# A change to a kernel

A Trainium2 kernel in raw Bass. Each change is traced through the code before it is run; then its result is given, and at the end why.

## The inputs

From the reference program:

~~~python
D_MODEL = 1024
BATCH = 1
SEQ = 256
DEPTH = 1
DEC_BATCH = 8
DEC_SEQ = 4
PAST_LEN = 256
PAGE_SIZE = 128
HEAD_DIM = 64
N_MIXERS = 4
MIX_W = D_MODEL
GROUP_W = MIX_W // N_MIXERS
H_A = GROUP_W // HEAD_DIM
H_B = GROUP_W // HEAD_DIM
H_C = GROUP_W // HEAD_DIM
H_D = GROUP_W // HEAD_DIM
LORA_W = 64
LORA_A = 64
LORA_G = 128
A_PROJ = 3 * GROUP_W + LORA_W + LORA_A + LORA_G
B_PROJ = 3 * GROUP_W + H_B
C_PROJ = 2 * GROUP_W
D_PROJ = 3 * GROUP_W
IN_W = A_PROJ + B_PROJ + C_PROJ + D_PROJ
IN_SPLITS = (A_PROJ, A_PROJ + B_PROJ, A_PROJ + B_PROJ + C_PROJ)
CHUNK = 128
Q_BLOCK = 128
DIL_PATTERNS = ((128, 1), (512, 4), (2048, 16))
DIL_MAX_WINDOW = 2048
N_MEM = 256
CA_HEADS = 4
CA_HEAD_DIM = D_MODEL // CA_HEADS
CA_W = CA_HEADS * CA_HEAD_DIM
PEER_HEADS = 8
PEER_DK = 256
N_KEYS = 128
N_EXPERTS = N_KEYS * N_KEYS
PEER_TOPK = 16
PEER_BLOCK = 128
FORGET_BIAS = 3.0
NORM_EPS = 1e-6
GN_EPS = 64e-5
NEG_INF = -1e30
kernel_name = "hybrid_rwkv7_fox_sgu_dilated_peer_step"
~~~

The reference program's inputs, by name, type and shape:

~~~text
x_prompt: float32 [1, 256, 1024]
x_sample: float32 [8, 4, 1024]
mem_prompt: float32 [1, 256, 1024]
state_a_wkv: float32 [1, 8, 4, 64, 64]
state_a_shift: float32 [1, 8, 1024]
cache_b_k: float32 [1, 20, 128, 4, 64]
cache_b_v: float32 [1, 20, 128, 4, 64]
cache_b_logf: float32 [1, 20, 128, 4]
cache_d_k: float32 [1, 8, 256, 4, 64]
cache_d_v: float32 [1, 8, 256, 4, 64]
cache_mem_k: float32 [1, 8, 256, 4, 256]
cache_mem_v: float32 [1, 8, 256, 4, 256]
page_table: int32 [8, 2]
norm_g: float32 [1, 3, 1024]
w_in: float32 [1, 1024, 3076]
b_f: float32 [1, 4]
a_mu: float32 [1, 1024]
a_w0: float32 [1, 256]
a_w2: float32 [1, 64, 256]
a_a0: float32 [1, 256]
a_a2: float32 [1, 64, 256]
a_g2: float32 [1, 128, 256]
a_kk: float32 [1, 256]
a_ka: float32 [1, 256]
a_rk: float32 [1, 4, 64]
a_lnw: float32 [1, 256]
a_lnb: float32 [1, 256]
c_lng: float32 [1, 256]
c_lnb: float32 [1, 256]
c_ws: float32 [1, 4, 128, 128]
c_bs: float32 [1, 4, 128]
out_g: float32 [1, 1024]
w_out: float32 [1, 1024, 1024]
ca_mem_g: float32 [1, 1024]
ca_wq: float32 [1, 1024, 1024]
ca_wk: float32 [1, 1024, 1024]
ca_wv: float32 [1, 1024, 1024]
ca_wo: float32 [1, 1024, 1024]
peer_wq: float32 [1, 1024, 2048]
peer_keys: float32 [1, 8, 2, 128, 128]
peer_u: float32 [1, 16384, 1024]
peer_v: float32 [1, 16384, 1024]
final_g: float32 [1024]
~~~

## The kernel

This version passes the check below. Parts that the changes do not touch are left out, as marked.

~~~python
from contextlib import ExitStack
import concourse.bass as bass
import numpy as np
from concourse import mybir
ALU = mybir.AluOpType
ACT = mybir.ActivationFunctionType
F32 = mybir.dt.float32
I32 = mybir.dt.int32
U32 = mybir.dt.uint32
X = mybir.AxisListType.X
P = 128
D = 1024
KC = D // P
T = 256
B, Q = 8, 4
TS = B * Q
N = T + TS
TILES = [(0, P), (P, P), (T, TS)]
HD = 64
PAST = 256
PAGE = 128
# ... lines 22 to 28 left out
BLOCKS = (
# ... lines 30 to 34 left out
    + [("w_out", 256 * i, 256, "T") for i in range(4)]
    + [("ca_wq", 256 * i, 256, "F") for i in range(4)]
    + [("ca_wo", 256 * i, 256, "T") for i in range(4)]
    + [("peer_wq", 256 * i, 256, "F") for i in range(8)]
# ... lines 39 to 44 stand in the diff
WCOLS = 260
BQ, BK, CU, DQ, DK = 8, 10, 12, 14, 16
# ... lines 47 to 49 left out
    for b, (name, c0, n, form) in enumerate(BLOCKS):
# ... lines 51 to 56 left out
UNITS, LAST = linear_units()
ADDS = ("w_out", "ca_wo")
# ... lines 59 to 99 left out
        mult = sum(((off >= 0) & (off <= w) & (off % d == 0)) * 1.0 for w, d in DIL)
# ... lines 101 to 112 left out
    where, at = {}, 0
# ... lines 114 to 125 left out
class Steps:
# ... lines 127 to 129 left out
    def sem(self, name):
        if name not in self.sems:
            self.sems[name] = self.new(name)
            self.order.setdefault(name, [])
        return self.sems[name]
    def inc(self, name, step=None):
        s = self.sem(name)
        self.order[name].append(step)
        return s, 1
    def at(self, name, step):
        s = self.sem(name)
        order = self.known.get(name)
        return s, 1 if order is None else order.index(step) + 1
    def now(self, name):
        return self.sem(name), len(self.order[name])
def sbuf_map(nc):
    m = {}
    at = [(nc.sbuf_base + 63) // 64 * 64]
    places = {}
    def put(name, *shape, dt=F32, rows=P):
        size = int(np.prod(shape)) * 4
        places[name] = at[0]
        m[name] = nc.alloc_sbuf_tensor_at(name, [rows, *shape], dt, offset=at[0])
        at[0] += (size + 63) // 64 * 64
        return m[name]
    put("const", CONST.shape[1])
    put("cols", NCOLS)
    put("xT", KC, N)
    put("W", RING, KC, WCOLS)
    put("YT", KC, N)
# ... lines 160 to 165 stand in the diff
    put("xm", 2, D)
    norms_end = at[0]
    at[0] = base
    put("hT", 18, N)
    put("hTok", 3, TW)
    at[0] = max(at[0], norms_end)
# ... lines 172 to 203 left out
    end, at[0] = at[0], mix
# ... lines 205 to 212 left out
    put("sg", 2, P)
    put("QB", 2, B, 2, 32)
    put("SS", 2, PAST + TS)
# ... lines 216 to 224 stand in the diff
    at[0] = mix2
    assert at[0] <= nc.sbuf_usable_end, at[0]
    at[0] = max(at[0], end)
    at[0] = base
# ... lines 229 to 232 left out
    peer = at[0]
# ... lines 234 to 243 left out
    at[0] = peer
# ... lines 245 to 267 left out
    at[0] = places["YT"]
    put("qPa", KC, N)
    at[0] = places["const"] + 4 * CONST_AT["m_ab"][0]
# ... lines 271 to 273 left out
def build(nc, io, steps_known=None):
    ctx = ExitStack()
    with ctx:
        S = Steps(lambda n: ctx.enter_context(nc.semaphore(n)), steps_known)
        M = sbuf_map(nc)
        PS = ctx.enter_context(nc.psum_tensor("ps", [P, 8, 512], F32))
# ... lines 280 to 282 left out
def program(nc, io, S, M, PS, block):
    inc, at, now = S.inc, S.at, S.now
    def cst(name, rows=P, cols=None):
        a, n = CONST_AT[name]
        return M["const"][0:rows, a:a + (cols or n)]
# ... lines 288 to 293 left out
    xT, W, YT, stat, stage = M["xT"], M["W"], M["YT"], M["stat"], M["stage"]
    hT, hTok = M["hT"], M["hTok"]
    ident = cst("ident")
    lw, aa, gg, kk, kp, bh, kh, t1, KR = (M[k] for k in ("lw", "aa", "gg", "kk", "kp", "bh", "kh", "t1", "KR"))
    dlt, lora = M["dlt"], M["lora"]
    Gc, Pp, Pi, t2 = (dlt[:, 2 * j:2 * j + 2, :] for j in range(4))
    TOK, WA, U0, U0n, YLT, Y0 = (M[k] for k in ("TOK", "WA", "U0", "U0n", "YLT", "Y0"))
# ... lines 301 to 310 stand in the diff
        + [s for h in range(1, 7) for s in (("lin", 33 + h), ("score", h))] + [("score", 7), ("peer", 0)])
    X1, XN, gr, hX, QX, MK, MV, MR, SCx, PTx, SSx, PTy, softx = (
        M[k] for k in ("X1", "XN", "gr", "hX", "QX", "MK", "MV", "MR", "SCx", "PTx", "SSx", "PTy", "softx"))
# ... lines 314 to 317 left out
    def x_of_block(b):
        return "xT" if b < 12 or 24 <= b < 28 or b >= 32 else "xmT" if b < 20 else "YT"
    def peer_tiles():
        return ((0, 0, 8), (1, 8, 8), (2, 16, 2))
    AUNITS = [(BQ, BK, TBV, 2, h, qb) for h in range(4) for qb in range(2)] \
        + [(DQ, DK, TDV, 6, h, qb) for h in range(4) for qb in range(2)]
    NA = len(AUNITS)
    SC, PT, LFU, lf, soft = (M[k] for k in ("SC", "PT", "LFU", "lf", "soft"))
    KTB, VB, KTD, VD, VL, QB, SS, PTs = (M[k] for k in ("KTB", "VB", "KTD", "VD", "VL", "QB", "SS", "PTs"))
# ... lines 327 to 342 left out
        return M[name][0:m].rearrange("p a b -> p (a b)")[:, 0:4 * m].rearrange("p (a b) -> p a b", a=4)
    XB, XV, XU = (M[k][0:TS].rearrange("p a b -> p (a b)").rearrange("p (b f) -> p b f", b=B)
# ... lines 345 to 350 stand in the diff
    @block.sync
    def _(sp):
        sp.dma_start(M["x"][:, 0, :], io["x_all"][0:P, :]).then_inc(S.sem("x0_in"), 16)
        sp.dma_start(M["cols"][:], io["cols"]).then_inc(S.sem("cols_in"), 16)
        sp.dma_start(M["const"][:], io["const"]).then_inc(S.sem("const_in"), 16)
        sp.dma_start(M["x"][:, 1, :], io["x_all"][P:T, :]).then_inc(S.sem("x1_in"), 16)
# ... lines 357 to 362 stand in the diff
                sp.wait_ge(S.sem("pe_lin"), LAST[b - RING])
            sp.dma_start(W[:, b % RING, :, 0:n], io[name].rearrange("(k p) n -> p k n", p=P)[:, :, c0:c0 + n])\
                .then_inc(S.sem(f"w{b % RING}_in"), 16)
# ... lines 366 to 370 left out
        sp.dma_start(M["shift"][:], io["shift"]).then_inc(S.sem("rwp_in"), 16)
        sp.dma_start(S0T[:], io["s0T"]).then_inc(S.sem("rwp_in"), 16)
        for a, n, name in ((0, GW, "c_lng"), (GW, GW, "c_lnb"), (2 * GW, 4, "b_f")):
            sp.dma_start(M["rows"][:, a:a + n], io[name].to_broadcast([P, n])).then_inc(S.sem("rows_in"), 16)
        for b in range(3, 20):
            load_block(b)
        sp.wait_ge(*at("act_lin", ("unit", LAST[11])))
        n_out = 0
        for name, src in (("o_bk", hT[:, BK:BK + 2, :]), ("o_dk", hT[:, DK:DK + 2, :]),
                          ("o_tok0", hTok[:, 0, :]), ("o_tok1", hTok[:, 1, :]), ("o_tok2", hTok[0:TS, 2, :])):
            sp.dma_start(io[name], src).then_inc(S.sem("out_sp"), 16)
# ... lines 382 to 388 left out
        sp.wait_ge(*at("dve_y", "a"))
# ... lines 390 to 396 stand in the diff
        sp.dma_start(io["o_lf"], lf[:]).then_inc(S.sem("out_sp"), 16)
        sp.wait_ge(*at("dve_sg", ("v", 2)))
        sp.dma_start(io["o_cv"], VL[0:TS, 2, :]).then_inc(S.sem("out_sp"), 16)
        for b in range(20, 23):
            load_block(b)
# ... lines 402 to 404 left out
        for t, (t0, m) in enumerate(TILES):
            sp.dma_start(X1[0:m, t, :], io["x_all"][t0:t0 + m, :]).then_inc(S.sem("X1_in"), 16)
        for r in range(3):
            sp.dma_start(gr[:, r, :], io["gains"][r:r + 1, :].to_broadcast([P, D])).then_inc(S.sem("gr_in"), 16)
# ... lines 409 to 412 left out
        for i in range(2 * B):
# ... lines 414 to 416 left out
            sp.dma_start(MR[:, i % 4, :], io["mk_s" if i < B else "mv_s"][i % B]).then_inc(S.sem(f"mr{i % 4}_in"), 16)
# ... lines 418 to 426 left out
        for t, (t0, m) in enumerate(TILES):
            sp.wait_ge(*at("dve_fin", ("y", t)))
            sp.dma_start(io["o_y"][t0:t0 + m, :], X1[0:m, t, :]).then_inc(S.sem("out_sp"), 16)
        sp.wait_ge(S.sem("out_sp"), 16 * (n_out + 8))
# ... lines 431 to 437 stand in the diff
                    pe.wait_ge(*at("dve_xT", npose[0] - 6))
                for j in range(4):
                    k = 4 * half + j
                    ins = tr(xpose_bank(npose[0])[:, j * P:j * P + m], src[0:m, k * P:(k + 1) * P], ident[0:m, 0:m])
                ins.then_inc(*inc(done, npose[0]))
                npose[0] += 1
        pe.wait_ge(S.sem("const_in"), 16)
# ... lines 445 to 472 stand in the diff
            ins.then_inc(*inc("pe_rw", "lora_w"))
# ... lines 474 to 480 left out
        def headsum(src, bank, step):
            for c in range(2):
# ... lines 483 to 492 stand in the diff
        def rw_tile(t):
            t0, m = TILES[t]
# ... lines 495 to 500 stand in the diff
                pe.wait_ge(*at("act_rw", ("y0", t - 1)))
            for j, src in enumerate((KR[:, :, 0, :], bh, kh, vT)):
# ... lines 503 to 505 left out
            ins.then_inc(*inc("pe_rw", ("tok", t)))
# ... lines 507 to 511 left out
            for i, par, c, h, ph in heads():
                ins = mm(PS[0:m, 2 + par, c * 2 * m:(c + 1) * 2 * m], bh[ph, c, t0:t0 + m],
                         KR[ph, c, 0:2, t0:t0 + m], start=True, stop=True)
            ins.then_inc(*inc("pe_rw", ("x1", t)))
            for i, par, c, h, ph in heads():
# ... lines 517 to 522 stand in the diff
                         bh[ph, c, t0:t0 + m], start=True, stop=True)
            ins.then_inc(*inc("pe_rw", ("x3", t)))
            def four(bank, lhs, rhs, step):
                for i in range(4):
# ... lines 527 to 532 stand in the diff
                pe.wait_ge(*at("act_rw", ("P2", t)))
# ... lines 534 to 560 stand in the diff
                mm(PS[0:m, 6, hs(h)], R(i), TOK[0:m, 0, hs(h)], start=True, stop=True)
# ... lines 562 to 567 stand in the diff
            ins.then_inc(*inc("pe_rw", ("u0", t)))
# ... lines 569 to 580 left out
            for cc in range(4):
# ... lines 582 to 590 left out
                ins.then_inc(*inc("pe_rw", ("mn", t, cc)))
        def rw_scan():
            pe.wait_ge(*at("dve_rw", ("mn", 1)))
# ... lines 594 to 599 stand in the diff
                             start=True, stop=True)
                ins.then_inc(*inc("pe_rw", ("st", n)))
        def rw_sample():
            hs = lambda h: slice(h * HD, (h + 1) * HD)
            pe.wait_ge(*at("dve_rw", ("T", 2)))
# ... lines 605 to 624 left out
        def rw_out():
# ... lines 626 to 641 left out
        def attn():
            for s in range(NA + 2):
                if s < NA:
                    u = s
                    qc, kc, _, _, h, qb = AUNITS[u]
# ... lines 647 to 661 left out
                    ins.then_inc(*inc("pe_at", ("sc", u)))
# ... lines 663 to 668 stand in the diff
                    ins.then_inc(*inc("pe_at", ("pt", u)))
                if s >= 2:
                    u = s - 2
                    _, _, vc, _, h, qb = AUNITS[u]
                    pe.wait_ge(*at("act_at", ("pt", u)))
# ... lines 674 to 678 left out
                                 start=kt == 0, stop=kt == qb, skip_group_check=True)
# ... lines 680 to 685 stand in the diff
                if t == 2:
# ... lines 687 to 692 left out
        def sattn():
            for g, (kc, vc) in enumerate(((BK, TBV), (DK, TDV))):
                ps = PS[:, 2 + g, :]
                if g == 0:
                    pe.wait_ge(*at("dve_sg", ("y", 2)))
                    pe.wait_ge(*at("pool_sa", "q"))
                    pe.wait_ge(*at("dve_sa", "lfn"))
                    pe.wait_ge(S.sem("gath_in"), 16 * 16)
# ... lines 701 to 715 left out
            for g in range(2):
                pe.wait_ge(*at("dve_sa", ("p", g)))
                for kt in range(2):
                    tr(PS[:, 4 + g, kt * P:(kt + 1) * P], SS[:, g, kt * P:(kt + 1) * P], ident)
                tr(PS[0:TS, 4 + g, 2 * P:3 * P], SS[:, g, PAST:], ident).then_inc(*inc("pe_sa", ("pt", g)))
            for g, vc in enumerate((TBV, TDV)):
                pe.wait_ge(*at("act_sa", ("pt", g)))
                pe.wait_ge(S.sem("gv_in" if g == 0 else "dv_in"), 16 * 16 if g == 0 else 16)
# ... lines 724 to 733 left out
        def gnorm():
            for g in range(4):
                pe.wait_ge(*at("act_gn", ("sq", g)))
                if g == 0:
                    pe.wait_ge(*at("act_sa", ("pt", 1)))
# ... lines 739 to 741 left out
        def norm(i):
# ... lines 743 to 753 left out
        def cross(_):
            nu = len(CUNITS)
            for s in range(nu + 2):
                if s < nu:
                    h, qb = CUNITS[s]
                    if s == 0:
                        pe.wait_ge(*at("act_lin", ("unit", LAST[27])))
# ... lines 761 to 768 left out
                if 1 <= s <= nu:
                    u = s - 1
                    pe.wait_ge(*at("dve_cx", ("p", u)))
                    if u >= 2:
                        pe.wait_ge(*at("act_cx", ("pt", u - 2)))
                    for kt in range(2):
                        ins = tr(PS[:, 4 + u % 2, kt * P:(kt + 1) * P], SCx[:, u % 2, kt * P:(kt + 1) * P], ident)
                    ins.then_inc(*inc("pe_cx", ("pt", u)))
                if s >= 2:
                    u = s - 2
                    h, qb = CUNITS[u]
                    pe.wait_ge(*at("act_cx", ("pt", u)))
# ... lines 781 to 790 left out
        def scross(_):
            pe.wait_ge(*at("pool_cx", "q"))
            for b in range(B):
                rows = slice(32 * (b // 2), 32 * (b // 2) + 32)
                pe.wait_ge(S.sem(f"mr{b % 4}_in"), 16 * (b // 4 + 1))
# ... lines 796 to 805 left out
            for b in range(B):
                pe.wait_ge(S.sem(f"mr{b % 4}_in"), 16 * ((b + B) // 4 + 1))
# ... lines 808 to 821 left out
        def score(h):
# ... lines 823 to 826 left out
            pe.wait_ge(*at("act_lin", ("unit", LAST[32 + h])))
# ... lines 828 to 835 left out
        def peer(_):
            pe.wait_ge(S.sem("act_s"), NIT)
            residual([2])
            def rounds(t, it, j):
                for k in range(TOPK):
                    pe.wait_ge(S.sem(f"v{k % NR}_in"), (it * (TOPK // NR) + k // NR + 1) * 16)
# ... lines 842 to 855 left out
            for half in range(2):
# ... lines 857 to 874 stand in the diff
                attn()
            elif stage_name == "sgu":
                sgu()
            elif stage_name == "sattn":
# ... lines 879 to 887 left out
            elif stage_name == "rw_tile":
# ... lines 889 to 896 left out
    def _(act):
        A = nc.scalar.activation
        act.wait_ge(S.sem("const_in"), 16)
        for i, (kind, t) in enumerate(NORMS0):
            m = rows_of(kind, t)
            act.wait_ge(S.sem(f"{kind}{t}_in"), 16)
# ... lines 903 to 906 left out
        for i, (kind, t) in enumerate(NORMS0):
            m = rows_of(kind, t)
# ... lines 909 to 920 stand in the diff
                if name == "w_in" and t is None:
                    j = c0 // P if c0 < 1536 else (c0 - 1796) // P + CU if c0 < 2052 else (c0 - 2308) // P + DQ
                    dst = hT[:, j, :]
                    scale = HD ** -0.5 if j in (BQ, BQ + 1, DQ, DQ + 1) else 1.0
                elif name == "ca_wq":
                    dst, scale = hX[:, c0 // P, :], 256 ** -0.5
                elif name == "peer_wq":
                    dst = qP(c0 // P)
                elif name == "w_in":
                    m = TILES[t][1]
                    off = {1536: TBV, 2052: TCV, 2820: TDV}[c0]
                    dst, src = hTok[0:m, t, off:off + nn], PS[0:m, u % 2, 0:nn]
                else:
                    k = u - LAST[11]
                    dst, src = stage[:, k % 2, :], PS[:, u % 2, 0:256]
                    if k >= 2:
                        act.wait_ge(S.sem(f"out_stage{k % 2}"), 16 * (k // 2))
                ins = A(dst, src, ACT.Copy, scale=scale)
                ins.then_inc(*inc("act_lin", ("unit", u + 1)))
                if 12 <= b < 20:
                    act.wait_ge(*at("act_lin", ("unit", u + 1)))
# ... lines 942 to 950 stand in the diff
                    ins = A(dst[:, c, :], PS[:, bank + c, 0:N], ACT.Sigmoid, bias=col(name, c))
                ins.then_inc(*inc("act_rw", step))
# ... lines 953 to 970 stand in the diff
            A(TOK[0:m, 0, :], PS[0:m, 6, 0:GW], ACT.Copy)
# ... lines 972 to 988 stand in the diff
            act.wait_ge(*at("pe_rw", ("y0", t)))
# ... lines 990 to 995 stand in the diff
            act.wait_ge(*at("pe_rw", "var"))
            A(t2, PS[:, 2:4, 0:N], ACT.Sqrt, scale=1.0 / HD, bias=cst("eps")[:, 1:2]).then_inc(*inc("act_rw", "yrs"))
        def log_forget():
            act.wait_ge(*at("dve_lf", "x"))
            for step, src, dst, kw in (("abs", 0, 12, {}), ("exp", 12, 12, {"scale": -1.0}), ("ln", 12, 12, {"bias": 1.0})):
                f = {"abs": ACT.Abs, "exp": ACT.Exp, "ln": ACT.Ln}[step]
                A(soft[:, dst:dst + 12], soft[:, src:src + 12], f, **kw).then_inc(*inc("act_lf", step))
                act.wait_ge(*now("act_lf"))
        def attn():
            for s in range(NA + 1):
# ... lines 1006 to 1010 left out
                if s >= 1:
                    u = s - 1
                    w = P * (AUNITS[u][5] + 1)
                    act.wait_ge(*at("pe_at", ("pt", u)))
                    if u >= 2:
# ... lines 1016 to 1021 stand in the diff
                A(VL[0:m, t, :], hTok[0:m, t, TCV:TCV + GW], ACT.Gelu, accum_out=soft[0:m, 32 + t:33 + t])\
# ... lines 1023 to 1028 stand in the diff
        def sattn():
            for g in range(2):
                act.wait_ge(*at("dve_sa", ("sc", g)))
                A(SS[:, g, :], SS[:, g, :], ACT.Exp, bias=soft[:, 48 + g:49 + g], accum_out=soft[:, 50 + g:51 + g])\
                    .then_inc(*inc("act_sa", ("p", g)))
            for g in range(2):
                act.wait_ge(*at("pe_sa", ("pt", g)))
                A(PTs[:, g, 0:2, :].rearrange("p a b -> p (a b)"), PS[:, 4 + g, 0:2 * P], ACT.Copy)
                A(PTs[0:TS, g, 2, :], PS[0:TS, 4 + g, 2 * P:3 * P], ACT.Copy).then_inc(*inc("act_sa", ("pt", g)))
        def gnorm():
# ... lines 1039 to 1046 left out
        def norm(i):
# ... lines 1048 to 1060 left out
        def cross(_):
            nu = len(CUNITS)
            for s in range(nu + 1):
                if s < nu:
                    act.wait_ge(*at("dve_cx", ("mx", s)))
                    if s >= 2:
                        act.wait_ge(*at("pe_cx", ("pt", s - 2)))
                    A(SCx[:, s % 2, :], PS[:, 2 + s % 2, 0:MEM], ACT.Exp, bias=softx[:, 8 + s % 2:9 + s % 2],
                      accum_out=softx[:, 10 + s % 2:11 + s % 2]).then_inc(*inc("act_cx", ("p", s)))
                if s >= 1:
                    u = s - 1
                    act.wait_ge(*at("pe_cx", ("pt", u)))
                    if u >= 2:
                        act.wait_ge(*at("pe_cx", ("o", u - 2)))
                    A(PTx[:, u % 2, :, :].rearrange("p a b -> p (a b)"), PS[:, 4 + u % 2, 0:2 * P], ACT.Copy)\
                        .then_inc(*inc("act_cx", ("pt", u)))
        def scross(_):
# ... lines 1078 to 1085 left out
        def score(h):
# ... lines 1087 to 1091 left out
        def peer(_):
# ... lines 1093 to 1102 left out
            def finish(t):
                src = PS[:, 2 + 2 * t:4 + 2 * t, :] if t < 2 else PS[0:TS, 0:2, :]
# ... lines 1105 to 1111 left out
                act.wait_ge(*now("act_fin"))
                A(M["gs"][0:m, 8 + t:9 + t], M["gs"][0:m, 4 + t:5 + t], ACT.Sqrt, scale=1.0 / D, bias=cst("eps", m, 1))\
                    .then_inc(*inc("act_fin", ("rms", t)))
            for t, it0, n in peer_tiles():
# ... lines 1116 to 1119 left out
                else:
                    for j in range(n):
# ... lines 1122 to 1128 stand in the diff
            elif stage_name in EXTRA:
                EXTRA[stage_name](arg)
            elif stage_name == "lf":
# ... lines 1132 to 1138 left out
            elif stage_name == "gnorm":
                gnorm()
            elif stage_name == "rw_pre":
                rw_pre()
            elif stage_name == "rw_kk":
# ... lines 1144 to 1149 stand in the diff
        for j in range(2):
            act.wait_ge(S.sem(f"out_stage{j}"), 16 * ((nst + 1 - j) // 2))
    @block.vector
    def _(dve):
        V = nc.vector
# ... lines 1155 to 1159 left out
        def feature_major(n, src_xn, kind, t, dst, gain, done):
            m = rows_of(kind, t)
            t0 = TILES[t][0]
# ... lines 1163 to 1167 left out
        for i, (kind, t) in enumerate(NORMS0):
# ... lines 1169 to 1175 left out
            if i >= 1:
                kd, tt = NORMS0[i - 1]
                feature_major(2 * i - 2, None, kd, tt, M["xT"] if kd == "x" else M["xmT"], "g0" if kd == "x" else "gm", "dve_xT")
        feature_major(8, None, "xm", 1, M["xmT"], "gm", "dve_xT")
        def link(ins, sem="dve_seq", step=None):
            ins.then_inc(*inc(sem, step))
# ... lines 1182 to 1187 stand in the diff
            dve.wait_ge(S.sem("rwp_in"), 16 * 5)
            V.tensor_copy(M["shiftc"][:, :, 0:1], pa[:, :, T - 1:T])
            link(V.tensor_copy(M["shiftc"][:, :, 1:], pa[:, :, T + Q - 1::Q]), "dve_rw", "shiftc")
            TT(dlt[:, :, 1:T], pa[:, :, 0:T - 1], pa[:, :, 1:T], ALU.subtract)
# ... lines 1192 to 1198 left out
        def rw_kk():
# ... lines 1200 to 1202 left out
            TT(t2, kk[:], kk[:], ALU.mult).then_inc(*inc("dve_rw", "kksq"))
# ... lines 1204 to 1223 left out
            ins.then_inc(*inc("dve_rw", "bon"))
        def rw_vec():
# ... lines 1226 to 1230 left out
            TT(KR[:, :, 1, :], Pp, rT, ALU.mult).then_inc(*inc("dve_rw", "kh"))
            dve.wait_ge(*at("pe_rw", "bonus"))
            link(TT(aa[:], PS[:, 4:6, 0:N], vT, ALU.mult), "dve_rw", "bonus")
        def rw_tile(t):
            t0, m = TILES[t]
# ... lines 1236 to 1253 left out
            for par in range(2):
                src = PS[0:m, 6 + par, 0:2 * m].rearrange("p (c s) -> p c s", c=2)
# ... lines 1256 to 1291 left out
        def rw_scan():
            for n in range(8):
                dve.wait_ge(*at("pe_rw", ("st", n)))
                for c in range(2):
                    last = n * CH + CH - 1
                    ins = STT(ST[:, n + 1, c, :], PS[:, 2 + n % 2, c * HD:(c + 1) * HD], Pp[:, c, last:last + 1],
                              NPr[:, n, c, :], ALU.mult, ALU.add)
                link(ins, "dve_st", n)
        def rw_sample():
# ... lines 1301 to 1314 left out
        def rw_out():
# ... lines 1316 to 1336 left out
        def log_forget():
            dve.wait_ge(*at("act_lin", ("unit", LAST[6])))
# ... lines 1339 to 1345 left out
            STT(lf[:].rearrange("p t h -> p (t h)"), soft[:, 0:12], 0.0, soft[:, 12:24], ALU.min, ALU.subtract)\
                .then_inc(*inc("dve_lf", "lf"))
            dve.wait_ge(*now("dve_lf"))
        def attn():
            for s in range(NA + 2):
                if s < NA:
                    qc, _, _, _, h, qb = AUNITS[s]
# ... lines 1353 to 1366 left out
                    if s >= 2:
                        dve.wait_ge(*at("pe_at", ("pt", s - 2)))
# ... lines 1369 to 1378 left out
                if s >= 2:
                    u = s - 2
                    _, _, _, yc, h, qb = AUNITS[u]
# ... lines 1382 to 1385 left out
        def sgu():
# ... lines 1387 to 1403 left out
            for t, (t0, m) in enumerate(TILES):
# ... lines 1405 to 1408 left out
                else:
                    for c in range(2):
                        ins = TT(M["sg"][:, c, 0:m].rearrange("p (b q) -> p b q", q=Q),
                                 mix[:, c, :].rearrange("p (b q) -> p b q", q=Q),
                                 M["bsr"][:, c, 0:Q].unsqueeze(1).to_broadcast([P, B, Q]), ALU.add)
                    link(ins)
# ... lines 1415 to 1422 stand in the diff
                V.tensor_copy(M["LFP"][:, pg, :].rearrange("p (b h t) -> p b h t", b=B, h=4),
                              lfg[:, :, pg, :].unsqueeze(3).to_broadcast([P, B, 4, Q]))
# ... lines 1425 to 1432 left out
                link(V.tensor_reduce(soft[:, 48 + g:49 + g], SS[:, g, :], X, ALU.max, negate=True), "dve_sa", ("sc", g))
            for g in range(2):
                dve.wait_ge(*at("act_sa", ("p", g)))
                link(V.reciprocal(soft[:, 52 + g:53 + g], soft[:, 50 + g:51 + g]))
                V.tensor_scalar(SS[:, g, :], SS[:, g, :], soft[:, 52 + g:53 + g], None, ALU.mult)\
                    .then_inc(*inc("dve_sa", ("p", g)))
# ... lines 1439 to 1447 left out
        def gnorm():
# ... lines 1449 to 1455 left out
        def linear_add(b):
# ... lines 1457 to 1460 left out
            for u in range(LAST[b - 1], LAST[b]):
                _, cc, nn, t = UNITS[u]
                m, c0 = TILES[t][1], BLOCKS[b][1]
                dve.wait_ge(*at("pe_lin", ("unit", u + 1)))
                x = X1[0:m, t, c0:c0 + nn]
                TT(x, x, PS[0:m, u % 2, 0:nn], ALU.add).then_inc(S.sem("dve_lin"), 1)
        def norm(i):
# ... lines 1468 to 1474 left out
        def cross(_):
# ... lines 1476 to 1494 left out
        def scross(_):
# ... lines 1496 to 1500 left out
        def peer(_):
# ... lines 1502 to 1546 left out
            def body(it, par, x, last=False):
# ... lines 1548 to 1556 left out
                for k in range(TOPK):
                    dve.wait_ge(S.sem(f"u{k % NR}_in"), (it * (TOPK // NR) + k // NR + 1) * 16)
# ... lines 1559 to 1571 left out
            def finish(t):
                m = TILES[t][1]
                dve.wait_ge(*at("act_fin", ("rms", t)))
                src = PS[:, 2 + 2 * t:4 + 2 * t, :] if t < 2 else PS[0:TS, 0:2, :]
# ... lines 1576 to 1579 left out
                dve.wait_ge(*now("dve_fin"))
            dve.wait_ge(*now("dve_seq"))
# ... lines 1582 to 1596 left out
        EXTRA = {"norm": norm, "cross": cross, "scross": scross, "peer": peer, "lin": linear_add}
        for stage_name, arg in ORDER:
# ... lines 1599 to 1616 left out
            elif stage_name == "rw_tile":
# ... lines 1618 to 1620 left out
            elif stage_name == "rw_sample":
                rw_sample()
            elif stage_name == "rw_out":
                rw_out()
# ... lines 1625 to 1630 stand in the diff
        G.memset(ST[:, 0, :, :], 0.0).then_inc(*inc("pool_rw", "zero"))
        for c in range(2):
# ... lines 1633 to 1635 left out
            for dst, src in ((XB, TOK[0:TS, 1, c * P:(c + 1) * P]), (XV, TOK[0:TS, 3, c * P:(c + 1) * P]),
                             (XU, U0[0:TS, c * P:(c + 1) * P])):
                ins = G.tensor_tensor(dst, src.unsqueeze(1).to_broadcast([TS, B, P]),
# ... lines 1639 to 1644 stand in the diff
            for h in range(4):
                ph = slice(HD * (h % 2), HD * (h % 2) + HD)
                for par in range(2):
                    a = par * 16 + h * Q
# ... lines 1649 to 1664 stand in the diff
        pool.wait_ge(*at("act_lin", ("unit", LAST[27])))
        for c in range(KC):
# ... lines 1667 to 1672 left out
        def gather(name, it, k, par):
            ring, idx = (UR, M["idxu"]) if name == "u" else (VR, M["idxv"])
# ... lines 1675 to 1677 left out
            G.indirect_dma_start(ring[:, k % NR, :], None, io[f"peer_{name}"],
                                 bass.IndirectOffsetOnAxis(ap=idx[:, par, k:k + 1], axis=0))\
                .then_inc(S.sem(f"{name}{k % NR}_in"), 16)
        def gathers(it, par, left=2):
# ... lines 1682 to 1702 left out
def kernel(**inputs):
# ... lines 1704 to 1706 left out
    ins, outs = {}, {}
# ... lines 1708 to 1715 left out
        ins[k] = f[k][0]
# ... lines 1717 to 1750 left out
        io = {}
# ... lines 1752 to 1757 left out
    for _ in range(2):
# ... lines 1759 to 1763 left out
    tok = np.concatenate([r[f"o_tok{t}"] for t in range(3)])
    bv, dv = tok[:, TBV:TBV + GW].reshape(N, 4, HD), tok[:, TDV:TDV + GW].reshape(N, 4, HD)
    lf = r["o_lf"].transpose(1, 0, 2).reshape(3 * P, 4)
# ... lines 1767 to 1777 left out
~~~

## The check

Each version is built for the chip and then run in the instruction-level simulator with its race detector on. The run must end, and the outputs must be finite and agree with the reference within bounds. A version can fail by a data race, a semaphore race, a deadlock, NaN or inf, wrong values, a read of memory that it has not written, or a refusal by the build. The simulator fills memory that was never written with NaN and refuses most reads of bytes that still belong to an earlier tile.

## Change 1, to the kernel above

~~~diff
--- before.py
+++ after.py
@@ -39,6 +39,7 @@
 )
 RING = 3
 NR = 8
+GAP = 3
 AHEAD = 4
 NIT = 18
 LINKS = 15
@@ -160,6 +161,9 @@
     put("stat", 32)
     put("stage", 2, 256)
     put("rows", 776)
+    put("lfg", B * 2, 4)
+    put("pt", B * 2, dt=I32)
+    put("idx", B * 2, dt=U32)
     base = at[0]
     put("x", 3, D)
     put("xn", 2, D)
@@ -216,9 +220,6 @@
     put("PTs", 2, 3, P)
     put("LFP", 2, P)
     put("LFN", P, rows=TS)
-    put("lfg", B * 2, 4)
-    put("pt", B * 2, dt=I32)
-    put("idx", B * 2, dt=U32)
     mix2, at[0] = at[0], mix
     put("SQ", KC, N)
     put("RS", 4, N)
@@ -301,10 +302,9 @@
     MT, NPr, ST, S0T = M["MT"], M["NP"], M["ST"], M["S0T"]
     rT, kT, vT = hT[:, 0:2, :], hT[:, 2:4, :], hT[:, 4:6, :]
     ORDER = (
-        [("lin", b) for b in range(12)] + [("rw_pre", 0), ("lin", 12), ("rw_kk", 0), ("lin", 13), ("lin", 14),
-         ("rw_vec", 0), ("rw_tile", 0), ("rw_tile", 1), ("rw_scan", 0), ("rw_tile", 2), ("rw_sample", 0), ("rw_out", 0)]
-        + [("lf", 0), ("lin", 15), ("lin", 16), ("lin", 17), ("attn", 0), ("sgu", 0), ("lin", 18), ("lin", 19),
-           ("sattn", 0), ("gnorm", 0)]
+        [("lin", b) for b in range(4)] + [("rw_pre", 0), ("rw_kk", 0), ("rw_vec", 0), ("rw_tile", 0), ("rw_tile", 1),
+         ("rw_scan", 0), ("rw_tile", 2), ("rw_sample", 0), ("rw_out", 0), ("fill", 11), ("lf", 0), ("attn", 0),
+         ("sgu", 0), ("sattn", 0), ("fill", 19), ("gnorm", 0)]
         + [("lin", b) for b in range(20, 24)] + [("norm", 0)] + [("lin", b) for b in range(24, 28)]
         + [("cross", 0), ("scross", 0)] + [("lin", b) for b in range(28, 32)] + [("norm", 1)]
         + [("lin", 32), ("score", 0), ("lin", 33)]
@@ -345,6 +345,7 @@
                   for k in ("AB", "AK", "A1"))
     def xpose_bank(j):
         return PS[:, 2 + j % 6, :]
+    paced = {}
     NORMS0 = [("x", t) for t in range(3)] + [("xm", t) for t in range(2)]
     def rows_of(kind, t):
         return TILES[t][1] if kind == "x" else P
@@ -357,6 +358,7 @@
         sp.dma_start(M["x"][0:TS, 2, :], io["x_all"][T:N, :]).then_inc(S.sem("x2_in"), 16)
         for t in range(2):
             sp.dma_start(M["xm"][:, t, :], io["mem_prompt"][t * P:(t + 1) * P, :]).then_inc(S.sem(f"xm{t}_in"), 16)
+        sp.dma_start(M["pt"][:], io["page_table"].to_broadcast([P, B * 2])).then_inc(S.sem("pt_in"), 16)
         def load_block(b):
             name, c0, n, _ = BLOCKS[b]
             if b >= RING:
@@ -390,7 +392,6 @@
         sp.dma_start(M["wm"][:], io["wsT"]).then_inc(S.sem("sgu_in"), 16)
         sp.dma_start(M["wm4"][:], io["ws4"]).then_inc(S.sem("sgu_in"), 16)
         sp.dma_start(M["bsr"][:], io["bsr"]).then_inc(S.sem("sgu_in"), 16)
-        sp.dma_start(M["pt"][:], io["page_table"].to_broadcast([P, B * 2])).then_inc(S.sem("pt_in"), 16)
         sp.dma_start(KTD[:], io["dkT"]).then_inc(S.sem("dk_in"), 16)
         sp.dma_start(VD[:], io["dv"]).then_inc(S.sem("dv_in"), 16)
         sp.wait_ge(*at("dve_lf", "lf"))
@@ -431,7 +432,7 @@
     @block.tensor
     def _(pe):
         mm, tr = nc.tensor.matmul, nc.tensor.transpose
-        npose = [0]
+        npose, filled = [0], [KC * LAST[3]]
         def transposes(kind, t, src, m, done):
             for half in range(2):
                 if npose[0] >= 6:
@@ -445,28 +446,41 @@
         for i, (kind, t) in enumerate(NORMS0):
             pe.wait_ge(*at("dve_xn", (kind, t)))
             transposes(kind, t, M["xn"][:, i % 2, :], rows_of(kind, t), "pe_xT")
-        def linear(b, src="xT"):
-            name, c0, n, form = BLOCKS[b]
-            pe.wait_ge(S.sem(f"w{b % RING}_in"), 16 * (b // RING + 1))
-            w = W[:, b % RING, :, :]
-            for u in range(LAST[b - 1] if b else 0, LAST[b]):
-                _, cc, nn, t = UNITS[u]
+        def product(u, k):
+            b, cc, nn, t = UNITS[u]
+            src = x_of_block(b)
+            if k == 0:
+                if u == LAST[b - 1] or u == 0:
+                    pe.wait_ge(S.sem(f"w{b % RING}_in"), 16 * (b // RING + 1))
+                if u == LAST[11]:
+                    pe.wait_ge(*at("dve_xT", 9))
                 if u >= 2:
                     dve, count = EVAC[u - 2]
                     pe.wait_ge(S.sem("dve_lin" if dve else "act_lin"), count)
-                a = M[src]
+            a, w = M[src], W[:, b % RING, k, :]
+            if t is None:
+                ins = mm(PS[:, u % 2, 0:a.shape[2]], w[:, cc:cc + nn], a[:, k, :], start=k == 0, stop=k == KC - 1)
+            else:
+                t0, m = TILES[t]
+                ins = mm(PS[0:m, u % 2, 0:nn], a[:, k, t0:t0 + m], w[:, 0:nn], start=k == 0, stop=k == KC - 1)
+            if k == KC - 1:
+                ins.then_inc(*inc("pe_lin", ("unit", u + 1)))
+        def linear(b):
+            for u in range(LAST[b - 1] if b else 0, LAST[b]):
                 for k in range(KC):
-                    if t is None:
-                        ins = mm(PS[:, u % 2, 0:a.shape[2]], w[:, k, cc:cc + nn], a[:, k, :],
-                                 start=k == 0, stop=k == KC - 1)
-                    else:
-                        t0, m = TILES[t]
-                        ins = mm(PS[0:m, u % 2, 0:nn], a[:, k, t0:t0 + m], w[:, k, 0:nn],
-                                 start=k == 0, stop=k == KC - 1)
-                ins.then_inc(*inc("pe_lin", ("unit", u + 1)))
+                    product(u, k)
+        def gap(label, n=GAP):
+            for _ in range(min(n, KC * LAST[19] - filled[0])):
+                product(*divmod(filled[0], KC))
+                filled[0] += 1
+            paced[label] = filled[0] // KC
+        def fill(b):
+            gap(("fill", b), max(0, KC * LAST[b] - filled[0]))
         def rw_pre():
             pe.wait_ge(S.sem("rwp_in"), 16 * 5)
             pe.wait_ge(*at("dve_xT", 9))
+            gap("xs", 16)
+            gap("tanh", 12)
             pe.wait_ge(*at("act_rw", "tanh"))
             for c in range(2):
                 ins = mm(PS[:, 2 + c, 0:N], lora[0:64, c * P:(c + 1) * P], t1[0:64, 0, :], start=True, stop=True)
@@ -483,10 +497,12 @@
                 ins = mm(PS[:, bank + c, 0:N], cst("headsum"), src[:, c, :], start=True, stop=True)
             ins.then_inc(*inc("pe_rw", step))
         def rw_kk():
+            gap("kksq", 12)
             pe.wait_ge(*at("dve_rw", "kksq"))
             pe.wait_ge(*at("act_rw", "sigw"))
             headsum(t2, 2, "kkn")
         def rw_vec():
+            gap("bon", 24)
             pe.wait_ge(*at("dve_rw", "bon"))
             pe.wait_ge(*at("act_rw", "siga"))
             headsum(t2, 4, "bonus")
@@ -495,6 +511,7 @@
             a1t, a3t, a2t, a4t, a16, off = tile_mats(t)
             if t == 0:
                 pe.wait_ge(*at("act_rw", "g"))
+                gap("kh", 8)
                 pe.wait_ge(*at("dve_rw", "kh"))
             else:
                 pe.wait_ge(*at("dve_rw", ("mn", t - 1)))
@@ -517,6 +534,7 @@
                 ins = mm(PS[0:m, 4 + par, c * 2 * m:(c + 1) * 2 * m], kh[ph, c, t0:t0 + m],
                          KR[ph, c, 0:2, t0:t0 + m], start=True, stop=True)
             ins.then_inc(*inc("pe_rw", ("x2", t)))
+            gap(("tok", t))
             pe.wait_ge(*at("act_rw", ("tok", t)))
             for i, par, c, h, ph in heads():
                 ins = mm(PS[0:m, 6 + par, c * m:(c + 1) * m], KR[ph, c, 0, t0:t0 + m],
@@ -527,6 +545,7 @@
                     ins = mm(PS[0:m, bank, i * m:(i + 1) * m], lhs(i), rhs(i), start=True, stop=True)
                 ins.then_inc(*inc("pe_rw", (step, t)))
             R, PA, PTA, PB, PTB = ((lambda i, q=quad(k, m): q[:, i, :]) for k in ("R", "PA", "PTA", "PB", "PTB"))
+            gap(("R0", t))
             pe.wait_ge(*at("dve_rw", ("R0", t)))
             four(2, a1t, a16, "P2")
             if t == 2:
@@ -534,27 +553,33 @@
                 four(4, PA, R, "R1")
             else:
                 four(3, a16, a1t, "P2T")
+                gap(("P2T", t))
                 pe.wait_ge(*at("act_rw", ("P2", t)))
                 four(4, PA, R, "R1")
                 pe.wait_ge(*at("act_rw", ("P2T", t)))
                 four(5, PTA, PA, "P4")
                 four(2, PA, PTA, "P4T")
+                gap(("P4T", t))
                 pe.wait_ge(*at("act_rw", ("P4", t)))
                 pe.wait_ge(*at("dve_rw", ("R1", t)))
                 four(3, PB, R, "R2")
                 pe.wait_ge(*at("act_rw", ("P4T", t)))
                 four(4, PTB, PB, "P8")
+                gap(("P8", t))
                 pe.wait_ge(*at("act_rw", ("P8", t)))
                 pe.wait_ge(*at("dve_rw", ("R2", t)))
                 four(2, PA, R, "R3")
+                gap(("R3", t))
                 pe.wait_ge(*at("dve_rw", ("R3", t)))
                 for i in range(4):
                     ins = tr(PS[:, 5, i * P:(i + 1) * P], R(i), ident)
                 ins.then_inc(*inc("pe_rw", ("T16", t)))
                 four(4, off, R, "Q")
+                gap(("Q", t))
                 pe.wait_ge(*at("act_rw", ("T16", t)))
                 pe.wait_ge(*at("act_rw", ("Q", t)))
                 four(3, PTA, PB, "Z")
+            gap(("T", t))
             pe.wait_ge(*at("dve_rw", ("T", t)))
             hs = lambda h: slice(h * HD, (h + 1) * HD)
             for i, par, c, h, ph in heads():
@@ -562,6 +587,7 @@
                 ins = mm(PS[0:m, 6, 256 + h * HD:256 + (h + 1) * HD], a2t(i), TOK[0:m, 3, hs(h)],
                          start=True, stop=True)
             ins.then_inc(*inc("pe_rw", ("wa", t)))
+            gap(("wa", t))
             pe.wait_ge(*at("act_rw", ("wa", t)))
             for i, par, c, h, ph in heads():
                 ins = mm(PS[0:m, 7, hs(h)], R(i), WA[0:m, 1, hs(h)], start=True, stop=True)
@@ -594,6 +620,7 @@
             pe.wait_ge(*at("pool_rw", "zero"))
             for n in range(8):
                 if n:
+                    gap(("st", n))
                     pe.wait_ge(*at("dve_st", n - 1))
                 for c in range(2):
                     ins = mm(PS[:, 2 + n % 2, c * HD:(c + 1) * HD], MT[:, n, c, :], ST[:, n, c, :],
@@ -663,6 +690,7 @@
                 if 1 <= s <= NA:
                     u = s - 1
                     qb = AUNITS[u][5]
+                    gap(("p", u))
                     pe.wait_ge(*at("dve_at", ("p", u)))
                     for kt in range(qb + 1):
                         ins = tr(PS[:, 4 + u % 2, kt * P:(kt + 1) * P], SC[:, u % 2, kt * P:(kt + 1) * P], ident)
@@ -680,6 +708,7 @@
                     ins.then_inc(*inc("pe_at", ("o", u)))
         def sgu():
             for t, (t0, m) in enumerate(TILES):
+                gap(("sg", t), 4)
                 pe.wait_ge(*at("dve_sg", ("v", t)))
                 if t == 0:
                     pe.wait_ge(*at("dve_at", ("o", NA - 1)))
@@ -857,18 +886,16 @@
                 ins = mm(PS[0:TS, half, :], cst("groupsum"), M["VR"][:, 0, half * 512:(half + 1) * 512],
                          start=True, stop=True)
             ins.then_inc(*inc("pe_fin", "sum"))
-        EXTRA = {"norm": norm, "cross": cross, "scross": scross, "score": score, "peer": peer}
+        EXTRA = {"norm": norm, "cross": cross, "scross": scross, "score": score, "peer": peer, "fill": fill}
         pe.wait_ge(*at("dve_xT", 5))
         for stage_name, arg in ORDER:
             if stage_name == "lin":
-                if arg == 12:
-                    pe.wait_ge(*at("dve_xT", 9))
                 if arg == 20:
                     pe.wait_ge(*at("dve_gn", 3))
                 elif arg == 28:
                     pe.wait_ge(*at("act_cx", "ys"))
                     pe.wait_ge(*at("dve_cx", ("o", len(CUNITS) - 1)))
-                linear(arg, x_of_block(arg))
+                linear(arg)
             elif stage_name in EXTRA:
                 EXTRA[stage_name](arg)
             elif stage_name == "attn":
@@ -909,12 +936,20 @@
             act.wait_ge(*at("act_sq", i))
             A(stat[0:m, 8 + i:9 + i], stat[0:m, i:i + 1], ACT.Sqrt, scale=1.0 / D,
               bias=cst("eps", m, 1)).then_inc(*inc("act_rms", i))
+        taken = [LAST[3]]
+        def catch_up(label):
+            while taken[0] < paced[label]:
+                evacuate_units(taken[0], taken[0] + 1)
+                taken[0] += 1
+        def fill(b):
+            catch_up(("fill", b))
         def evacuate(b):
-            name = BLOCKS[b][0]
-            if name in ADDS:
-                return
-            for u in range(LAST[b - 1] if b else 0, LAST[b]):
-                _, cc, nn, t = UNITS[u]
+            if BLOCKS[b][0] not in ADDS:
+                evacuate_units(LAST[b - 1] if b else 0, LAST[b])
+        def evacuate_units(first, end):
+            for u in range(first, end):
+                b, cc, nn, t = UNITS[u]
+                name = BLOCKS[b][0]
                 c0 = BLOCKS[b][1] + cc
                 act.wait_ge(*at("pe_lin", ("unit", u + 1)))
                 src, scale = PS[:, u % 2, 0:N], 1.0
@@ -942,9 +977,11 @@
                     out = io["o_memk"][c0:c0 + P, :] if t is None else io["o_memv"][t * P:(t + 1) * P, c0:c0 + 256]
                     act.dma_start(out, stage[:, k % 2, :]).then_inc(S.sem(f"out_stage{k % 2}"), 16)
         def rw_pre():
+            catch_up("xs")
             act.wait_ge(*at("dve_rw", "xs"))
             A(t1[0:64, 0, :], hT[0:64, 6, :], ACT.Tanh).then_inc(*inc("act_rw", "tanh"))
             A(t1[:, 1, :], hT[:, 7, :], ACT.Sigmoid).then_inc(*inc("act_rw", "sigg"))
+            catch_up("tanh")
             for step, name, bank, dst in (("sigw", "w0", 2, lw), ("siga", "a0", 4, aa)):
                 act.wait_ge(*at("pe_rw", "lora_w" if bank == 2 else "lora_a"))
                 for c in range(2):
@@ -953,18 +990,22 @@
             act.wait_ge(*at("pe_rw", "lora_g"))
             A(gg[:], PS[:, 6:8, 0:N], ACT.Copy).then_inc(*inc("act_rw", "g"))
         def rw_kk():
+            catch_up("kksq")
             act.wait_ge(*at("dve_rw", "kkm"))
             A(t2, t2, ACT.Sqrt).then_inc(*inc("act_rw", "kkr"))
             act.wait_ge(*at("dve_rw", "Gx"))
             A(Pi, Gc, ACT.Exp, scale=-1.0).then_inc(*inc("act_rw", "Pi"))
             A(t1[:], t1[:], ACT.Exp).then_inc(*inc("act_rw", "Pex"))
             A(Pp, Gc, ACT.Exp).then_inc(*inc("act_rw", "P"))
+            catch_up("bon")
         def rw_tile(t):
             m = TILES[t][1]
             def take(dst, bank, step):
                 act.wait_ge(*at("pe_rw", (step, t)))
                 A(quad(dst, m), PS[0:m, bank, 0:4 * m].rearrange("p (a b) -> p a b", a=4), ACT.Copy)\
                     .then_inc(*inc("act_rw", (step, t)))
+            if t == 0:
+                catch_up("kh")
             act.wait_ge(*at("pe_rw", ("tok", t)))
             if t:
                 act.wait_ge(*at("pe_rw", ("mn", t - 1, 3)))
@@ -972,17 +1013,25 @@
             A(TOK[0:m, 1, :], PS[0:m, 6, GW:], ACT.Copy, scale=-1.0)
             A(TOK[0:m, 2:4, :], PS[0:m, 7, :].rearrange("p (a b) -> p a b", a=2), ACT.Copy)\
                 .then_inc(*inc("act_rw", ("tok", t)))
+            catch_up(("R0", t))
             take("PA", 2, "P2")
             if t < 2:
                 take("PTA", 3, "P2T")
+                catch_up(("P2T", t))
                 take("PB", 5, "P4")
                 take("PTB", 2, "P4T")
+                catch_up(("P4T", t))
                 take("PA", 4, "P8")
+                catch_up(("P8", t))
                 act.wait_ge(*at("pe_rw", ("R3", t)))
+                catch_up(("R3", t))
                 take("PTA", 5, "T16")
                 take("PB", 4, "Q")
+                catch_up(("Q", t))
+            catch_up(("T", t))
             act.wait_ge(*at("pe_rw", ("wa", t)))
             A(WA[0:m], PS[0:m, 6, :].rearrange("p (a b) -> p a b", a=2), ACT.Copy).then_inc(*inc("act_rw", ("wa", t)))
+            catch_up(("wa", t))
             act.wait_ge(*at("pe_rw", ("u0", t)))
             A(U0[0:m], PS[0:m, 7, 0:GW], ACT.Copy)
             A(U0n[0:m], PS[0:m, 7, 0:GW], ACT.Copy, scale=-1.0).then_inc(*inc("act_rw", ("u0n", t)))
@@ -990,6 +1039,9 @@
             t0 = TILES[t][0]
             A(Y0[:, :, t0:t0 + m], PS[:, 4, 0:2 * m].rearrange("p (a b) -> p a b", a=2), ACT.Copy)\
                 .then_inc(*inc("act_rw", ("y0", t)))
+        def rw_scan():
+            for n in range(1, 8):
+                catch_up(("st", n))
         def rw_out():
             act.wait_ge(*at("dve_rw", "yc"))
             A(t1[:], Y0[:], ACT.Square).then_inc(*inc("act_rw", "ysq"))
@@ -1016,6 +1068,7 @@
                         act.wait_ge(*at("pe_at", ("o", u - 2)))
                     A(PT[:, u % 2, :, :].rearrange("p a b -> p (a b)")[:, 0:w], PS[:, 4 + u % 2, 0:w], ACT.Copy)\
                         .then_inc(*inc("act_at", ("pt", u)))
+                    catch_up(("p", u))
         def sgu():
             act.wait_ge(*at("dve_y", "a"))
             for t, (t0, m) in enumerate(TILES):
@@ -1023,6 +1076,7 @@
                     .then_inc(*inc("act_sg", ("v", t)))
             A(hT[:, CU:CU + 2, :], hT[:, CU:CU + 2, :], ACT.Gelu).then_inc(*inc("act_sg", "u"))
             for t, (t0, m) in enumerate(TILES):
+                catch_up(("sg", t))
                 act.wait_ge(*at("dve_sg", ("var", t)))
                 A(soft[0:m, 44 + t:45 + t], soft[0:m, 38 + t:39 + t], ACT.Sqrt, scale=1.0 / GW,
                   bias=cst("eps", m, 1)).then_inc(*inc("act_sg", ("rms", t)))
@@ -1122,7 +1176,7 @@
                         finish(j)
                         weights(it0 + j, j)
             finish(2)
-        EXTRA = {"norm": norm, "cross": cross, "scross": scross, "score": score, "peer": peer}
+        EXTRA = {"norm": norm, "cross": cross, "scross": scross, "score": score, "peer": peer, "fill": fill}
         for stage_name, arg in ORDER:
             if stage_name == "lin":
                 evacuate(arg)
@@ -1144,6 +1198,8 @@
                 rw_kk()
             elif stage_name == "rw_tile":
                 rw_tile(arg)
+            elif stage_name == "rw_scan":
+                rw_scan()
             elif stage_name == "rw_out":
                 rw_out()
         nst = LAST[19] - LAST[11]
@@ -1182,6 +1238,9 @@
             dve.wait_ge(*now(sem))
         TT = V.tensor_tensor
         STT = V.scalar_tensor_tensor
+        dve.wait_ge(S.sem("pt_in"), 16)
+        dve.wait_ge(S.sem("const_in"), 16)
+        link(V.tensor_scalar(M["idx"][:], M["pt"][:], float(PAGE), cst("prow"), ALU.mult, ALU.add), "dve_sa", "idx")
         def rw_pre():
             pa = hT[:, 0:8, :]
             dve.wait_ge(*at("act_lin", ("unit", LAST[3])))
@@ -1415,8 +1474,6 @@
                 link(TT(YT[:, 4:6, t0:t0 + m], M["sg"][:, :, 0:m], hT[:, CU:CU + 2, t0:t0 + m], ALU.mult),
                      "dve_sg", ("y", t))
         def sattn():
-            dve.wait_ge(S.sem("pt_in"), 16)
-            link(V.tensor_scalar(M["idx"][:], M["pt"][:], float(PAGE), cst("prow"), ALU.mult, ALU.add), "dve_sa", "idx")
             dve.wait_ge(S.sem("glf_in"), 16 * 16)
             lfg = M["lfg"][:].rearrange("p (b g) h -> p b g h", g=2)
             for pg in range(2):
@@ -1625,6 +1682,10 @@
     @block.gpsimd
     def _(pool):
         G = nc.gpsimd
+        pool.wait_ge(*at("dve_sa", "idx"))
+        for i in range(B * 2):
+            G.indirect_dma_start(M["lfg"][:, i, :], None, io["lf_pool"],
+                                 bass.IndirectOffsetOnAxis(ap=M["idx"][:, i:i + 1], axis=0)).then_inc(S.sem("glf_in"), 16)
         pool.wait_ge(*at("dve_xn", ("xm", 1)))
         pool.wait_ge(*at("act_lin", ("unit", 1)))
         G.memset(MT[:], 0.0)
@@ -1639,6 +1700,12 @@
                                       cst("batch", TS).unsqueeze(2).to_broadcast([TS, B, P]), ALU.mult)
             ins.then_inc(*inc("pool_rw", ("x", c)))
         pool.wait_ge(*at("dve_y", "a"))
+        for name, dst, pool_rows in (("gath_in", KTB[:], "k_pool"), ("gv_in", VB[:], "v_pool")):
+            for i in range(B * 2):
+                b, pg = divmod(i, 2)
+                d = dst[:, b, pg, :, :].rearrange("p a b -> p (a b)") if name == "gath_in" else dst[:, b, pg, :]
+                G.indirect_dma_start(d, None, io[pool_rows], bass.IndirectOffsetOnAxis(ap=M["idx"][:, i:i + 1], axis=0))\
+                    .then_inc(S.sem(name), 16)
         G.memset(QB[:], 0.0).then_inc(*inc("pool_sa", "z"))
         pool.wait_ge(*now("pool_sa"))
         for g, qc in enumerate((BQ, DQ)):
@@ -1649,16 +1716,6 @@
                     ins = G.tensor_copy(QB[ph, g, par::2, h // 2, a:a + Q],
                                         hT[ph, qc + h // 2, T:N].rearrange("p (b q) -> p b q", q=Q)[:, par::2, :])
         ins.then_inc(*inc("pool_sa", "q"))
-        pool.wait_ge(*now("pool_sa"))
-        pool.wait_ge(*at("dve_sa", "idx"))
-        for name, dst, pool_rows, width in (("glf_in", M["lfg"][:], "lf_pool", 4), ("gath_in", KTB[:], "k_pool", 256),
-                                            ("gv_in", VB[:], "v_pool", 256)):
-            for i in range(B * 2):
-                b, pg = divmod(i, 2)
-                d = dst[:, i, :] if width == 4 else \
-                    (dst[:, b, pg, :, :].rearrange("p a b -> p (a b)") if name == "gath_in" else dst[:, b, pg, :])
-                G.indirect_dma_start(d, None, io[pool_rows], bass.IndirectOffsetOnAxis(ap=M["idx"][:, i:i + 1], axis=0))\
-                    .then_inc(S.sem(name), 16)
         pool.wait_ge(*at("dve_gn", 3))
         G.memset(QX[:], 0.0).then_inc(*inc("pool_cx", "z"))
         pool.wait_ge(*now("pool_cx"))
~~~

### Trace

1. Hunks in order.
 - `GAP = 3` is a new constant.
 - `lfg`, `pt` and `idx` move from the mixer scratch to below `base` (256+64+64 = 384 bytes).
 - `ORDER` keeps only `lin` 0 to 3 in front of the rw stages. Blocks 4 to 19 become gap work plus `("fill", 11)` and `("fill", 19)`.
 - `paced` is a new Python dict.
 - The SP load of `pt` moves to the start.
 - PE: `product`, `gap`, `fill`, and gap calls in the rw, attn and sgu stages (banks 0/1, `W` ring, `pe_lin`).
 - ACT: `catch_up` and `evacuate_units` (`act_lin`, `hT`, `hTok`, `stage`).
 - DVE: `idx` is computed early.
 - Pool: the `lfg` gathers go first, and the K/V gathers follow `dve_y "a"`.

2. Space and the moved names. The growth is 384 bytes below `base`, and the total cannot be formed because many `put` lines are left out. `idx` is written by DVE after `pt_in` and `const_in`. Pool waits `at("dve_sa", "idx")` before its gathers. `glf_in` still receives 16 DMAs of 16, which matches DVE's `16 * 16`. The new place lies below `base`, so `x`, `xn` and `hT` do not alias it. Closed.

3. Unit numbers.
 - Blocks 0 to 3 fill `hT[:, 0:8]`, 8 units, so `LAST[3]` = 8.
 - `hT` has 18 rows, so blocks 0 to 11 hold 18 feature units. The three token blocks (offsets 1536, 2052, 2820) add 3 tiles each, 9 in all, so `LAST[11]` = 27.
 - Blocks 12 to 19 produce `o_memk` in 128-wide units and `o_memv` in 256-wide units over two tiles. With `WCOLS` = 260, each 1024-wide output needs four blocks of 256, so every block has 2 units. `LAST[15]` = 35, `LAST[16]` = 37, `LAST[19]` = 43.

4. First gaps by hand. `filled` starts at 64. `xs` 16 gives 80 (`paced` 10), `tanh` 12 gives 92 (11), `kksq` 12 gives 104 (13), `bon` 24 gives 128 (16), and `kh` 8 gives 136 (17). Does the long `bon` gap lock up against ACT? Unit 15 starts inside it and needs unit 13 evacuated, which only `catch_up("bon")` does. ACT gets there after `kkm`, `Gx` and its exps. `kkm` needs PE's `kkn`, issued before the gap. The DVE lines leading to `Gx` are left out, but the `bonus` wait comes later, in `rw_vec`. Nothing printed closes a cycle here.

5. Tile gaps. Tiles 0 and 1 each have `tok`, `R0`, `P2T`, `P4T`, `P8`, `R3`, `Q`, `T` and `wa`: 9 gaps, 27 products. 136+27 = 163, then 190. The scan has 7 gaps, giving 211. Tile 2 has `tok`, `R0`, `T` and `wa`, giving 223. Unit u starts at product 8u, and unit u-2 ends at product 8(u-1)-1, nine products earlier. In gaps of three that is three gaps back. Example: unit 19 starts at 152 in `R3`, and unit 17 ended in `P2T`. ACT runs `catch_up(("P2T", 0))` right after taking `P2T`, which PE issued before that gap. No lock.

6. Do open groups in banks 0/1 survive the interleaving? The printed rw and attention matmuls write banks 2 and up. The Trainium skill's PSUM page says a first-matmul flag clears bits only in the bank and quadrants it writes, so a unit paused after three products keeps its sum. Some matmul lines are left out, but none of those printed touches bank 0 or 1 in these stages.

7. `("fill", 11)`: max(0, 216-223) = 0, so nothing is issued. Unit 26 ended at product 215, in `("R0", 2)`. Unit 27 began there too, after `at("dve_xT", 9)`. Attention therefore finds 27 units issued. `log_forget` needs `LAST[6]` = 15, also met.

8. Attention and sgu. `gap(("p", u))` runs for u = 0 to 15, 48 products: 223+48 = 271, 33 whole units. The sgu gaps add 4 each: 275 (34), 279 (34), 283 (35). No gap lies in `sattn`. The next filling call is `("fill", 19)`, which `ORDER` puts after `("sattn", 0)`. PE can therefore have signalled at most `pe_lin` = 35 while it is in `sattn`.

9. Does SP, which feeds those stages, need more than 35? SP runs `for b in range(3, 20): load_block(b)`, and `load_block` holds `sp.wait_ge(S.sem("pe_lin"), LAST[b - RING])`.
 - b = 15 waits for `LAST[12]` = 29.
 - b = 18 waits for `LAST[15]` = 35, reached only in the last sgu gap.
 - b = 19 waits for `LAST[16]` = 37, which takes 296 products.

 Only 283 exist before `fill(19)`.

10. What stands behind that wait on SP's stream? After the loop come the `act_lin` wait, the outputs, the `dve_y "a"` wait, then `M["wm"]`, `M["wm4"]` and `M["bsr"]` on `sgu_in`, then `sp.dma_start(KTD[:], ...)` on `dk_in` and `sp.dma_start(VD[:], ...)` on `dv_in`. All are unissued while SP sits at block 19.

11. Who waits for them before unit 37? In PE's `sattn`, `pe.wait_ge(S.sem("gv_in" if g == 0 else "dv_in"), 16 * 16 if g == 0 else 16)` needs `dv_in` = 16 at g = 1. That DMA is behind `pe_lin` >= 37, and the missing products are behind this wait in PE's own stream. The cycle is PE to `dv_in` to SP to `pe_lin` to PE, and no other engine increments `pe_lin`. In the earlier order `lin` 16 and 17 preceded attention, so SP had 37 in time.

12. The stop probably comes sooner: `wm` must have arrived before the sgu products read it, and at sgu tile 0 only 34 units exist. The `sgu_in` wait is in lines left out, but the cycle in step 11 does not depend on it. The engine counts involve no timing, so every schedule meets the cycle.

13. Remaining places. The K/V gathers used to wait for `dve_sa "idx"`, then computed in DVE's `sattn`. Now they follow `dve_y "a"` alone, while SP's outputs from lines 382 to 388 may still be unissued. Whether `KTB` or `VB` overlays their sources is in lines left out. At `dve_y "a"` PE is near product 223, 27 units, so SP stands at block 15 and has issued none of them. It never gets past block 19, so those outputs never run and that possible conflict has no second access. ACT's stage buffers pair `out_stage{k % 2}` with 16 * (k // 2), which is consistent.

14. Weighing. The possible overlap under the K/V gathers is unproved, and SP stops before those reads. The block 19 wait is certain: 37 units required against 35 issued. The forecast is a deadlock, with PE stopped in sgu or at the latest on `dv_in` in `sattn`.

Verdict before the run: it deadlocks (chance of passing: 3 in 100).

### Result

The version failed with a data race.

~~~text
RaceCondition: Serialization hazard (Pool instruction with Q7 core 4 reading SBUF partitions 64-79 then Pool instruction with Q7 core 0 reading SBUF partitions 64-79): the earlier instruction completes at semaphore $192 >= 256 and engine Pool has only waited for $192 >= 0 when the current instruction issues; two Q7 cores both reading, or both writing, the same 16 SBUF partitions at the same time can corrupt data and hang the Pool engine (seen on trn2 hardware). Make the Pool engine wait for the earlier instruction's completion before it issues the current one.
Earlier instruction:
I-5808 :  PL DMACopy out=[dt.float32@lfg_57_set+60:[[64, 128], [1, 4]]] in=[dt.float32@lf_pool_set:[[4, 2560], [1, 4]], dt.uint32@idx_59_set+15:[[16, 128], [1, 1]], R[Pool_last_index_5806]] queue=qPoolDynamic mode=Copy oob_is_err=True cce_op=AluOpType.bypass single_packet=False ant_dge_precooked=False  update:S[glf_in]+=16
Current instruction:
I-5923 :  PL TensorCopy out=[dt.float32@QB_114_set+65540:[[1024, 64], [128, 4], [1, 4]]] in=[dt.float32@hT_63_set+334336:[[5184, 64], [8, 4], [1, 4]]] 
~~~

## Trying a fix

The last `lfg` gather reads `idx` on partitions 64-79 with Q7 core 4 and completes at `glf_in` 256. The `QB` copy from `hT` starts at partition 64, so core 0 reads those partitions; Pool waited for 0. The change put the gathers ahead of these copies. The K/V gathers, also moved ahead, have the same slip on `gath_in` and `gv_in`. Pool must wait for `glf_in`; running K/V gathers after `("pool_sa", "q")` avoids waiting for both. A wait on `dk_in` also keeps them behind SP's earlier output issues. Steps 9 to 11 hold too: block 19 needs 37 units, 35 exist. Block 18 needs 35, but `sgu` tile 0 has 34. SP must issue `wm`, `KTD` and `VD` after block 14, which needs `LAST[11]` = 27.

~~~diff
--- before.py
+++ after.py
@@ -375,5 +375,5 @@
         for a, n, name in ((0, GW, "c_lng"), (GW, GW, "c_lnb"), (2 * GW, 4, "b_f")):
             sp.dma_start(M["rows"][:, a:a + n], io[name].to_broadcast([P, n])).then_inc(S.sem("rows_in"), 16)
-        for b in range(3, 20):
+        for b in range(3, 15):
             load_block(b)
         sp.wait_ge(*at("act_lin", ("unit", LAST[11])))
@@ -395,9 +395,11 @@
         sp.dma_start(KTD[:], io["dkT"]).then_inc(S.sem("dk_in"), 16)
         sp.dma_start(VD[:], io["dv"]).then_inc(S.sem("dv_in"), 16)
+        for b in range(15, 18):
+            load_block(b)
         sp.wait_ge(*at("dve_lf", "lf"))
         sp.dma_start(io["o_lf"], lf[:]).then_inc(S.sem("out_sp"), 16)
         sp.wait_ge(*at("dve_sg", ("v", 2)))
         sp.dma_start(io["o_cv"], VL[0:TS, 2, :]).then_inc(S.sem("out_sp"), 16)
-        for b in range(20, 23):
+        for b in range(18, 23):
             load_block(b)
         sp.wait_ge(*at("dve_gn", 3))
@@ -1701,10 +1703,5 @@
             ins.then_inc(*inc("pool_rw", ("x", c)))
         pool.wait_ge(*at("dve_y", "a"))
-        for name, dst, pool_rows in (("gath_in", KTB[:], "k_pool"), ("gv_in", VB[:], "v_pool")):
-            for i in range(B * 2):
-                b, pg = divmod(i, 2)
-                d = dst[:, b, pg, :, :].rearrange("p a b -> p (a b)") if name == "gath_in" else dst[:, b, pg, :]
-                G.indirect_dma_start(d, None, io[pool_rows], bass.IndirectOffsetOnAxis(ap=M["idx"][:, i:i + 1], axis=0))\
-                    .then_inc(S.sem(name), 16)
+        pool.wait_ge(S.sem("glf_in"), 16 * 16)
         G.memset(QB[:], 0.0).then_inc(*inc("pool_sa", "z"))
         pool.wait_ge(*now("pool_sa"))
@@ -1717,4 +1714,12 @@
                                         hT[ph, qc + h // 2, T:N].rearrange("p (b q) -> p b q", q=Q)[:, par::2, :])
         ins.then_inc(*inc("pool_sa", "q"))
+        pool.wait_ge(*now("pool_sa"))
+        pool.wait_ge(S.sem("dk_in"), 16)
+        for name, dst, pool_rows in (("gath_in", KTB[:], "k_pool"), ("gv_in", VB[:], "v_pool")):
+            for i in range(B * 2):
+                b, pg = divmod(i, 2)
+                d = dst[:, b, pg, :, :].rearrange("p a b -> p (a b)") if name == "gath_in" else dst[:, b, pg, :]
+                G.indirect_dma_start(d, None, io[pool_rows], bass.IndirectOffsetOnAxis(ap=M["idx"][:, i:i + 1], axis=0))\
+                    .then_inc(S.sem(name), 16)
         pool.wait_ge(*at("dve_gn", 3))
         G.memset(QX[:], 0.0).then_inc(*inc("pool_cx", "z"))
~~~

The waits order both kinds of gather against the `QB` copies. Blocks 15 to 17 load during attention at 29, 31 and 33 units. Blocks 18 and 19 load after `("v", 2)` and are first used in `fill(19)`, so the SP cycle is gone. The ring order and counts stay. The remaining risk is in left-out lines: a buffer under `KTB` or `VB` with a later reader, or an ordering that the earlier SP loop supplied. Chance of passing: 66 in 100.

The patched version passed the check.

The pass bears out the patch as a whole, though the patched version was not run on a chip; neither the SP hunks nor the `dk_in` wait ran alone. The gather hazard is cured, but the K/V gathers give up their place before the `QB` copies and wait for `KTD`. That `dk_in` wait guards a guessed overlap. "SP must issue" them "after block 14" is false: block 17 needs 33 units, which attention reaches. That `sgu` would stop for want of `wm` rests on an `sgu_in` wait in left-out lines, so it is likely only.

## Why change 1 failed

The Pool engine's Q7 cores are counted from an operand's start partition, so a gather over 128 partitions and a copy that starts at partition 64 give one set of partitions to two cores. The message supplies the deciding rule: two cores may not read the same 16 partitions unordered. Before the change the copies came first, and `pool.wait_ge(*now("pool_sa"))` held the gathers behind them.

The hazard is real on trn2. Whether this pair meets on a chip is unclear: by the Trainium skill's GPSIMD page each core starts its next instruction once its own share of the last is done, and an instruction completes when all eight cores are done, so the awaited memset might already separate them. The message gives that no credit.

The trace in hindsight. Step 13 reached the moved gathers but asked only whether `KTB` or `VB` overlay other data. Step 2 checked who writes `idx`, the `glf_in` count and the new addresses, and then wrote "Closed" without asking what Pool runs while the early gathers are still in flight. Neither compared the gathers with their new Pool neighbours, `G.tensor_copy(QB[ph, ...], hT[ph, ...])`.

Step 14 forecast the deadlock as what ends the run, but the copies wait for `dve_y "a"` and the memset, not for anything in `sgu` or `sattn`, so the race comes first. The unit counts of steps 8 and 9 recount correctly, so that second fault follows from the code. It was not run, since the race ended the run. The patched version lacks it: blocks 15 to 17 load after `VD`, and blocks 18 and 19 after the `o_cv` store.

Step 13 also dismissed the overlay question by relying on the predicted hang, which closes nothing for a version that runs on.

To carry over. When Pool instructions are reordered, compare the start partitions of their operands. Where two Q7 cores would both read, or both write, the same 16 partitions, Pool needs a wait or an explicit drain that shows the earlier instruction complete before it issues the later one. For an indirect gather its full semaphore count shows that; the checker gave the wait on the intervening memset no credit.
